# A change to a kernel

A Trainium2 kernel in Tile. Each change is traced through the code before it is run; then its result is given, and at the end why.

## The reference

~~~python
import jax, jax.numpy as jnp
from jax import lax
import numpy as np
D_MODEL = 1024
BATCH = 1
SEQ = 1024
DEPTH = 2
N_MIXERS = 2
NORM_EPS = 1e-5
DILATED_GROUPS = ((128, 1), (512, 4), (2048, 16))
N_GROUPS = len(DILATED_GROUPS)
ATTN_HEADS = 8
HEAD_DIM = D_MODEL // ATTN_HEADS
ATTN_WIDTH = ATTN_HEADS * HEAD_DIM
ATTN_IN = N_GROUPS * 3 * ATTN_WIDTH
ATTN_BLOCK = 128
ROPE_THETA = 10000.0
GLA_HEADS = 4
GLA_KEY_DIM = D_MODEL // 2
GLA_VAL_DIM = D_MODEL
GLA_DK = GLA_KEY_DIM // GLA_HEADS
GLA_DV = GLA_VAL_DIM // GLA_HEADS
GLA_GATE_RANK = 16
GLA_GATE_NORMALIZER = 16.0
GLA_CHUNK = 64
GLA_IN = 2 * GLA_KEY_DIM + 2 * GLA_VAL_DIM + GLA_GATE_RANK
D_FF = 4 * D_MODEL
kernel_name = "hybrid_dilated_attn_gla_sqrelu"
def rmsnorm(x, w):
    xf = x.astype(jnp.float32)
    y = xf * lax.rsqrt(jnp.mean(xf * xf, axis=-1, keepdims=True) + NORM_EPS)
    return (y * w.astype(jnp.float32)).astype(x.dtype)
def rope_tables(seq_len, dim):
    pos = jnp.arange(seq_len, dtype=jnp.float32)
    inv_freq = ROPE_THETA ** (-jnp.arange(0, dim, 2, dtype=jnp.float32) / dim)
    ang = pos[:, None] * inv_freq[None, :]
    return jnp.cos(ang), jnp.sin(ang)
def apply_rope(t, cos, sin):
    tf = t.astype(jnp.float32)
    half = tf.shape[-1] // 2
    t1, t2 = tf[..., :half], tf[..., half:]
    c = cos[None, :, None, :]
    s = sin[None, :, None, :]
    return jnp.concatenate([t1 * c - t2 * s, t2 * c + t1 * s], axis=-1)
def dilated_group_attention(q, k, v, dil, n_back):
    B, S, H, D = q.shape
    L = S // dil
    def to_res(t):
        return t.reshape(B, L, dil, H, D).transpose(0, 2, 3, 1, 4)
    C = min(ATTN_BLOCK, L)
    nb = -(-L // C)
    Lp = nb * C
    K = n_back + C
    qr = jnp.pad(to_res(q), ((0, 0), (0, 0), (0, 0), (0, Lp - L), (0, 0)))
    qr = qr.reshape(B, dil, H, nb, C, D)
    kv_pad = ((0, 0), (0, 0), (0, 0), (n_back, Lp - L), (0, 0))
    kr = jnp.pad(to_res(k), kv_pad)
    vr = jnp.pad(to_res(v), kv_pad)
    idx = jnp.arange(nb)[:, None] * C + jnp.arange(K)[None, :]
    kb = kr[:, :, :, idx, :]
    vb = vr[:, :, :, idx, :]
    s = jnp.einsum('bzhnqd,bzhnkd->bzhnqk', qr, kb)
    qi = jnp.arange(C)[:, None]
    kj = jnp.arange(K)[None, :]
    rel = qi - kj + n_back
    key_idx = jnp.arange(nb)[:, None, None] * C + kj[None] - n_back
    mask = (rel >= 0) & (rel <= n_back) & (key_idx >= 0)
    s = jnp.where(mask, s, -jnp.inf)
    m = jnp.max(s, axis=-1, keepdims=True)
    p = jnp.exp(s - m)
    l = jnp.sum(p, axis=-1)
    o = jnp.einsum('bzhnqk,bzhnkd->bzhnqd', p, vb) / l[..., None]
    lse = m[..., 0] + jnp.log(l)
    o = o.reshape(B, dil, H, Lp, D)[:, :, :, :L]
    o = o.transpose(0, 3, 1, 2, 4).reshape(B, S, H, D)
    lse = lse.reshape(B, dil, H, Lp)[:, :, :, :L]
    lse = lse.transpose(0, 3, 1, 2).reshape(B, S, H)
    return o, lse
def dilated_attention(h, w_in, w_out):
    B, S, _ = h.shape
    qkv = (h @ w_in).reshape(B, S, N_GROUPS, 3, ATTN_HEADS, HEAD_DIM)
    cos, sin = rope_tables(S, HEAD_DIM)
    outs, lses = [], []
    for g, (window, dil) in enumerate(DILATED_GROUPS):
        q = apply_rope(qkv[:, :, g, 0], cos, sin) * (HEAD_DIM ** -0.5)
        k = apply_rope(qkv[:, :, g, 1], cos, sin)
        v = qkv[:, :, g, 2].astype(jnp.float32)
        o_g, lse_g = dilated_group_attention(q, k, v, dil, window // dil)
        outs.append(o_g)
        lses.append(lse_g)
    alpha = jax.nn.softmax(jnp.stack(lses, axis=0), axis=0)
    o = jnp.sum(alpha[..., None] * jnp.stack(outs, axis=0), axis=0)
    return o.reshape(B, S, ATTN_WIDTH).astype(h.dtype) @ w_out
def gla_mixer(h, w_in, w_gate_up, b_gate, norm_w, w_out):
    B, S, _ = h.shape
    nc = S // GLA_CHUNK
    proj = h @ w_in
    s1 = GLA_KEY_DIM
    s2 = 2 * GLA_KEY_DIM
    s3 = s2 + GLA_VAL_DIM
    s4 = s3 + GLA_VAL_DIM
    q, k, v = proj[..., :s1], proj[..., s1:s2], proj[..., s2:s3]
    g_out, gate_lr = proj[..., s3:s4], proj[..., s4:]
    gk = gate_lr @ w_gate_up + b_gate
    log_a = jax.nn.log_sigmoid(gk.astype(jnp.float32)) / GLA_GATE_NORMALIZER
    def chunked(t, d):
        t = t.astype(jnp.float32).reshape(B, nc, GLA_CHUNK, GLA_HEADS, d)
        return t.transpose(0, 3, 1, 2, 4)
    qc = chunked(q, GLA_DK) * (GLA_DK ** -0.5)
    kc = chunked(k, GLA_DK)
    vc = chunked(v, GLA_DV)
    b = jnp.cumsum(chunked(log_a, GLA_DK), axis=-2)
    b_last = b[..., -1:, :]
    q_t = qc * jnp.exp(b)
    k_t = kc * jnp.exp(-b)
    causal = jnp.tril(jnp.ones((GLA_CHUNK, GLA_CHUNK), dtype=bool))
    A = jnp.where(causal, jnp.einsum('bhncd,bhnsd->bhncs', q_t, k_t), 0.0)
    o_intra = jnp.einsum('bhncs,bhnsv->bhncv', A, vc)
    U = jnp.einsum('bhncd,bhncv->bhndv', kc * jnp.exp(b_last - b), vc)
    decay = jnp.exp(b_last[..., 0, :])
    def step(state, inp):
        u, a = inp
        return a[..., None] * state + u, state
    init = jnp.zeros((B, GLA_HEADS, GLA_DK, GLA_DV), jnp.float32)
    _, s_prev = lax.scan(step, init, (jnp.moveaxis(U, 2, 0), jnp.moveaxis(decay, 2, 0)))
    s_prev = jnp.moveaxis(s_prev, 0, 2)
    o = o_intra + jnp.einsum('bhncd,bhndv->bhncv', q_t, s_prev)
    o = o.transpose(0, 2, 3, 1, 4).reshape(B, S, GLA_HEADS, GLA_DV)
    o = rmsnorm(o, norm_w)
    gate = jax.nn.silu(g_out.astype(jnp.float32)).reshape(B, S, GLA_HEADS, GLA_DV)
    o = (o * gate).reshape(B, S, GLA_VAL_DIM).astype(h.dtype)
    return o @ w_out
def sq_relu_mlp(h, w_up, w_down):
    a = jax.nn.relu(h @ w_up)
    return (a * a) @ w_down
def setup_inputs(seed: int = 0) -> dict:
    key = jax.random.key(seed)
    ks = jax.random.split(key, 16)
    n_attn = (DEPTH + 1) // N_MIXERS
    n_gla = DEPTH // N_MIXERS
    def w(k, shape, fan_in):
        return jax.random.normal(k, shape, jnp.float32) * (fan_in ** -0.5)
    def gain(k, shape):
        return 1.0 + 0.02 * jax.random.normal(k, shape, jnp.float32)
    return {
        "x": jax.random.normal(ks[0], (BATCH, SEQ, D_MODEL), jnp.float32),
        "norm_mix_w": gain(ks[1], (DEPTH, D_MODEL)),
        "norm_mlp_w": gain(ks[2], (DEPTH, D_MODEL)),
        "final_norm_w": gain(ks[3], (D_MODEL,)),
        "attn_w_in": w(ks[4], (n_attn, D_MODEL, ATTN_IN), D_MODEL),
        "attn_w_out": w(ks[5], (n_attn, ATTN_WIDTH, D_MODEL), ATTN_WIDTH),
        "gla_w_in": w(ks[6], (n_gla, D_MODEL, GLA_IN), D_MODEL),
        "gla_w_gate_up": w(ks[7], (n_gla, GLA_GATE_RANK, GLA_KEY_DIM), GLA_GATE_RANK),
        "gla_b_gate": 0.02 * jax.random.normal(ks[8], (n_gla, GLA_KEY_DIM), jnp.float32),
        "gla_norm_w": gain(ks[9], (n_gla, GLA_DV)),
        "gla_w_out": w(ks[10], (n_gla, GLA_VAL_DIM, D_MODEL), GLA_VAL_DIM),
        "mlp_w_up": w(ks[11], (DEPTH, D_MODEL, D_FF), D_MODEL),
        "mlp_w_down": w(ks[12], (DEPTH, D_FF, D_MODEL), D_FF),
    }
def reference(x, norm_mix_w, norm_mlp_w, final_norm_w, attn_w_in, attn_w_out,
              gla_w_in, gla_w_gate_up, gla_b_gate, gla_norm_w, gla_w_out,
              mlp_w_up, mlp_w_down):
    for i in range(DEPTH):
        h = rmsnorm(x, norm_mix_w[i])
        j = i // N_MIXERS
        if i % N_MIXERS == 0:
            x = x + dilated_attention(h, attn_w_in[j], attn_w_out[j])
        else:
            x = x + gla_mixer(h, gla_w_in[j], gla_w_gate_up[j], gla_b_gate[j],
                              gla_norm_w[j], gla_w_out[j])
        h = rmsnorm(x, norm_mlp_w[i])
        x = x + sq_relu_mlp(h, mlp_w_up[i], mlp_w_down[i])
    return rmsnorm(x, final_norm_w)
_drawn_inputs = setup_inputs
def setup_inputs(seed=0):
    import zlib
    import numpy as np
    out = dict(_drawn_inputs(seed))
    spreads = {}
    factors = {'norm_mix_w': 2.924,
     'final_norm_w': 9.054,
     'gla_b_gate': 8.0,
     'gla_norm_w': 20.291,
     'norm_mlp_w': 2.728}
    for name, (base, spread) in spreads.items():
        noise = np.random.default_rng([zlib.crc32(name.encode()), seed]).standard_normal(out[name].shape)
        drawn = base * np.exp(spread * noise) if base else spread * noise
        out[name] = __import__('jax').numpy.asarray(drawn.astype(out[name].dtype))
    for name, factor in factors.items():
        out[name] = (out[name] * factor).astype(out[name].dtype)
    return out
~~~

## The kernel

This version passes the check below. Parts that the changes do not touch are left out, as marked.

~~~python
import math
from collections import deque
from contextlib import ExitStack
import concourse.bass as bass
import concourse.tile as tile
from concourse import mybir
from concourse._compat import with_exitstack
F32 = mybir.dt.float32
F32R = mybir.dt.float32r
BF16 = mybir.dt.bfloat16
U32 = mybir.dt.uint32
AF = mybir.ActivationFunctionType
OP = mybir.AluOpType
# ... lines 14 to 16 left out
P = 128
D = 1024
S = 1024
NB = S // P
KT = D // P
HEADS = 8
HD = 128
# ... lines 24 to 36 left out
def hybrid_trunk(ctx, tc, x, norm_mix, norm_mlp, norm_fin, a_in, a_out, g_in, g_up, g_b, g_nw,
                 g_out, m_up, m_down, tab, msk, gmask, ident_d, out):
    nc = tc.nc
    pe, act, dve, pool, sp = nc.tensor, nc.scalar, nc.vector, nc.gpsimd, nc.sync
    cst = ctx.enter_context(tc.tile_pool(name="cst", bufs=1))
    wk = ctx.enter_context(tc.tile_pool(name="wk", bufs=1))
    psp = ctx.enter_context(tc.tile_pool(name="psp", bufs=8, space=PSUM))
    drp = ctx.enter_context(tc.tile_pool(name="drp", bufs=1, space=DRAM))
# ... lines 45 to 47 left out
    def k4(shape, dt, name):
        return wk.tile(shape, dt, name=name, tag="k4", bufs=25)
    def t2(shape, dt, name):
        return wk.tile(shape, dt, name=name, tag="t2", bufs=8)
    def r6(shape, name):
        return wk.tile(shape, F32, name=name, tag="r6", bufs=1)
    def sm(shape, name):
        return wk.tile(shape, F32, name=name, tag="sm", bufs=19)
    def bank(name):
        return psp.tile([P, 512], F32, name=name, tag="ps", bufs=8)
# ... lines 58 to 88 left out
    class Weights:
# ... lines 90 to 100 left out
        def add(self, src):
            self.slots.append(src)
# ... lines 103 to 109 left out
        def prep(self, eng=pool):
# ... lines 111 to 125 left out
            lo = k4(list(src.shape), F32R, "wlo")
# ... lines 127 to 151 left out
    a_in, a_out, g_in, g_out = a_in[0], a_out[0], g_in[0], g_out[0]
    ident = cst.tile([P, P], F32, name="ident")
# ... lines 154 to 156 left out
        sp.dma_start(t, bass.AP(tensor=row.tensor, offset=row.offset, ap=[[0, P], [1, D]]))
        return t
    def mm3(ps, sh, sl, mh, ml, start, stop):
        pe.matmul(ps, sh, mh, start=start, stop=False)
        pe.matmul(ps, sh, ml, start=False, stop=False)
        pe.matmul(ps, sl, mh, start=False, stop=stop)
    def split(hi, lo, src, on_act=True):
# ... lines 164 to 167 left out
        dve.tensor_tensor(lo, src, hi.bitcast(F32), op=OP.subtract)
# ... lines 169 to 172 left out
        act.activation(t, ss, AF.Ln, scale=scale, bias=eps)
        dve.tensor_scalar(v, ss, scale, EPS, op0=OP.mult, op1=OP.add)
        act.activation(y, t, AF.Exp, scale=-0.5)
# ... lines 176 to 190 left out
    def norm_scale(rows, wbc, step=512, y=None):
        y = row_rstd(rows) if y is None else y
        xn = [k4([P, D], F32, "xn") for _ in rows]
        for c in range(0, D, step):
            sl = slice(c, c + step)
            for i, r in enumerate(rows):
                if wbc is None:
                    dve.tensor_scalar(xn[i][:, sl], r[:, sl], y[:, i:i + 1], None, op0=OP.mult)
                else:
                    dve.scalar_tensor_tensor(xn[i][:, sl], r[:, sl], y[:, i:i + 1], wbc[:, sl], op0=OP.mult, op1=OP.mult)
        return xn
    def transpose_pair(src, hi, lo):
        ps = bank("pT").rearrange("p (k t) -> p k t", k=2)
        for k in range(2):
            for i in range(2):
                pe.transpose(ps[:, k, 128 * i:128 * i + 128], src(k, i), ident)
        split(hi, lo, ps)
    def turn_eight(srcs):
        ps = [bank("pT") for _ in range(2)]
        for n, src in enumerate(srcs):
            for e in range(2):
                k = slice(64 * e, 64 * e + 64)
                pe.transpose(ps[e][:, 64 * n:64 * n + 64], src[k, :], ident[k, k], tile_position=(64 * e, 0))
        return ps
    class Split:
        def __init__(self, hi, lo):
            self.hi, self.lo = hi, lo
        @staticmethod
        def at(tiles, k):
            n = 4 // len(tiles)
            return tiles[k // n][:, k % n, :]
        def parts(self, k):
            return self.at(self.hi, k), self.at(self.lo, k)
    def pieces(c, *sets):
        n = max(len(s) for s in sets)
        sl = slice(256 * c, 256 * c + 256)
        for j in range(n):
            yield tuple(s[j][:, :, sl] if len(s) == n else s[0][:, 2 * j:2 * j + 2, sl] for s in sets)
    class Halves:
        def __init__(self, xs, wbc, up, spill):
            self.xs, self.wbc, self.up, self.spill = xs, wbc, up, spill
            self.xn, self.y = {}, {}
            one = lambda name, dt: [h8([P, 4, 512], dt, name)]
            self.one = one
# ... lines 235 to 238 left out
        def norm(self, p, step=512):
            self.xn[p] = norm_scale([self.xs[p][:, 0, :], self.xs[p][:, 1, :]], self.wbc, step, self.y.pop(p, None))
            if self.spill is not None:
                sp.dma_start(self.spill[256 * p:256 * p + 256, :].rearrange("(i p) d -> p i d", p=P), self.xs[p])
        def turn(self, p, pairs=(0, 2, 1, 3)):
            if p % 2 == 0 and (p // 2, 0) not in self.a:
                for k in range(2):
                    self.a[p // 2, k] = self.one("a", F32)
            xn = self.xn[p]
            if self.wbc is not None:
                for c in range(2):
# ... lines 250 to 252 left out
                    for e, ps in enumerate(turn_eight([xn[i][:, n:n + 128] for n in cols for i in range(2)])):
                        act.activation(dst[:, :, :, e, :], ps.rearrange("p (k i t) -> p k i t", k=4, i=2), AF.Copy)
                return
            for kp in pairs:
                ps = bank("pT").rearrange("p (k t) -> p k t", k=2)
                for k in range(2):
                    for i in range(2):
                        c = 256 * kp + 128 * k
                        pe.transpose(ps[:, k, 128 * i:128 * i + 128], xn[i][:, c:c + 128], ident)
# ... lines 262 to 276 stand in the diff
            ps, s = self.ps[c, kp], self.up.h[("a11", "a12")[c]]
            for k in range(2):
# ... lines 279 to 290 stand in the diff
                h[name] = Split(hi(name + "h", F32R), lo(name + "l", F32R))
            s = h[name]
            for x, t in pieces(c, src, s.hi):
                act.activation(t, x, AF.Copy)
            for x, t, r in pieces(c, src, s.hi, s.lo):
                dve.tensor_tensor(r, x, t.bitcast(F32), op=OP.subtract)
        def combine(self, c, to, x, y, op):
            for t, u, v in pieces(c, to, x, y):
                dve.tensor_tensor(t, u, v, op=op)
        def cut(self, name, c):
            a = self.a
            src = {"a11": a.get((0, 0)), "a12": a.get((0, 1)), "a22": a.get((1, 1)),
                   "s1": getattr(self, "s1", None), "s2": getattr(self, "s2", None),
                   "s3": a.get((1, 0)), "s4": a.get((0, 1))}[name]
            self.split(name, src, c, self.one, self.two if name in ("s2", "s3", "s4") else self.one)
        def sum3(self):
            a = self.a
            for c in range(2):
                self.combine(c, a[1, 0], a[0, 0], a[1, 0], OP.subtract)
        def sum4(self):
            a = self.a
            for c in range(2):
                self.combine(c, a[0, 1], a[0, 1], self.s2, OP.subtract)
        def sum1(self, c):
            if c == 0:
                self.s1, self.s2 = self.two("s1", F32), self.two("s2", F32)
            self.combine(c, self.s1, self.a[1, 0], self.a[1, 1], OP.add)
        def sum2(self, c):
            self.combine(c, self.s2, self.s1, self.a[0, 0], OP.subtract)
        def middle(self, tb):
            if tb == 3:
                self.turn(0)
            elif tb == 4:
                self.split("a11", self.a[0, 0], 0, self.one, self.one)
                self.split("a12", self.a[0, 1], 0, self.one, self.one)
            elif tb == 5:
                self.turn(1)
            elif tb == 6:
                self.split("a11", self.a[0, 0], 1, self.one, self.one)
                self.split("a12", self.a[0, 1], 1, self.one, self.one)
            elif tb == 7:
                self.turn(2)
        def after(self, tb):
            up = self.up
            if tb == 7:
                self.sum1(0)
# ... lines 337 to 346 left out
        def finish(self):
            up, a = self.up, self.a
            P1, P2, P6, P5, P7, P4, P3 = range(7)
            def split(name, src, lo):
                for c in range(2):
                    self.split(name, src, c, self.one, lo)
# ... lines 353 to 358 left out
            self.turn(3)
# ... lines 360 to 502 left out
    class Ahead:
# ... lines 504 to 509 left out
        def plan(self, p):
# ... lines 511 to 513 left out
            def load():
                r["x"] = self.raw_tiles()
                for k in range(2):
                    for c, src in self.take(p, k):
                        sp.dma_start(r["x"][k][:, :, c:c + src.shape[-1]], src)
# ... lines 519 to 525 left out
            def cut(hi, lo, src, *stored):
                act.activation(hi, src, AF.Copy)
                def rest():
                    dve.tensor_tensor(lo, src, hi.bitcast(F32), op=OP.subtract)
                    if stored:
                        put(*stored)
                self.behind.append(rest)
            def less(dst, a, b):
                dve.tensor_tensor(dst, a, b, op=OP.subtract)
            def one():
                pair("ah", "al")
                cut(o["ah"][:, 0], o["al"][:, 0], block(0, 0))
                cut(o["ah"][:, 1], o["al"][:, 1], block(1, 0), "ah", "al")
# ... lines 539 to 563 left out
    class Trickle:
# ... lines 565 to 576 left out
        def rows(self, k):
            if k < 0:
                return
            raw, scale = self.raw.pop(k), gnw[:, k % 2:k % 2 + 1]
            both = [k4([P, D], F32R, n) for n in ("whi", "wlo")]
            act.activation(both[0], raw, AF.Copy, scale=scale)
            def rest():
                dve.scalar_tensor_tensor(both[1], raw, scale, both[0].bitcast(F32), op0=OP.mult, op1=OP.subtract)
                for t, to in zip(both, wout[k]):
                    sp.dma_start(to, t.bitcast(F32))
            self.behind.append(rest)
        def plan(self, p):
            r = {}
            def load():
                t = wk.tile([P, 3, 4, DK], F32, name="traw", tag="r6", bufs=1)
                x = t2([P, 4, DK], F32, "traw1")
                r.update(b11=t[:, 0], b12=t[:, 1], b22=t[:, 2], b21=x)
                for n, (k, b) in (("b11", (0, 0)), ("b21", (1, 0)), ("b22", (1, 1)), ("b12", (0, 1))):
                    sp.dma_start(r[n], cols(g_in, 512 * b + DK * p, DK, 4 * k, 4))
            def cut(src, hi, lo, i, j):
                both = k4([P, 2, 4, DK], F32R, "tb")
                h, l = both[:, 0], both[:, 1]
                act.activation(h, r[src], AF.Copy)
                def rest():
                    dve.tensor_tensor(l, r[src], h.bitcast(F32), op=OP.subtract)
                    for t, n, k in ((h, hi, i), (l, lo, j)):
                        sp.dma_start(self.out[p][PARTS.index(n)][:, 512 * k:512 * k + 512]
                                     .rearrange("p (a b) -> p a b", a=4), t.bitcast(F32))
                self.behind.append(rest)
# ... lines 606 to 634 left out
    class Up:
# ... lines 636 to 644 left out
        def load(self, p):
            if p < NP:
                self.raw[p] = [k4([P, 4, 256], F32, "raw") for _ in range(2)]
                for k in range(2):
                    sp.dma_start(self.raw[p][k], cols(self.w, 256 * p, 256, 4 * k, 4))
# ... lines 650 to 659 left out
        def cut(self, hi, lo, src):
            act.activation(hi, src, AF.Copy)
            self.remain(lambda: dve.tensor_tensor(lo, src, hi.bitcast(F32), op=OP.subtract))
        def remain(self, fn):
            fn()
# ... lines 665 to 704 left out
        def product(self, p, s, ks=range(4)):
# ... lines 706 to 713 left out
            first = s in (0, 1, 3, 5)
# ... lines 715 to 747 left out
        def add(self, p, s):
            st = self.st[p]
            if s == 1:
                c = st["c11"] = t2([P, 512], F32, "c11")
                dve.tensor_tensor(c, st["Y"], st["e1"], op=OP.add)
            elif s == 5:
                dve.tensor_tensor(st["rb"][:, 0, :], st["Z"], st["e3"], op=OP.add)
            else:
                c = st["c12"] = t2([P, 512], F32, "c12")
                dve.tensor_tensor(c, st["V"], st["e2"], op=OP.add)
# ... lines 758 to 770 left out
        def sums(self, p):
            st = self.st.pop(p)
            c11, c12, rb = st["c11"], st["c12"], st["rb"]
            s = k4([P, 2, 512], F32, "s12")
            dve.tensor_tensor(s[:, 0, :], rb[:, 0, :], rb[:, 1, :], op=OP.add)
            dve.tensor_tensor(s[:, 1, :], s[:, 0, :], c11, op=OP.subtract)
            self.store(p, 3, s)
            u = k4([P, 2, 512], F32, "s34")
            dve.tensor_tensor(u[:, 0, :], c11, rb[:, 0, :], op=OP.subtract)
            dve.tensor_tensor(u[:, 1, :], c12, s[:, 1, :], op=OP.subtract)
            self.store(p, 5, u)
        def run(self, tail):
# ... lines 783 to 789 left out
            for p in range(3, NP):
                first = 2 if p == 3 else 0
# ... lines 792 to 828 left out
    rscr = drp.tile([S], F32, name="rscr")
# ... lines 830 to 835 left out
    class Values:
# ... lines 837 to 845 left out
        def load(self, n):
            if n >= self.STEPS:
                return
            g, q, m = self.place(n)
            if q == 5:
                return
            k, c = self.BLOCKS[q]
            if q in (1, 2):
                t = self.kept[g, q, m] = k4([P, 2, 512], F32, "kept")
            else:
                t = self.raw[n] = k4([P, 2, 512], F32, "raw")
            sp.dma_start(t, cols(self.w, self.first[g] + 512 * c, 512, 4 * k + 2 * m, 2))
# ... lines 858 to 861 left out
        def total(self, n):
# ... lines 863 to 881 left out
        def rounded(self, n):
            if n not in self.t:
                self.total(n)
            t = self.t.pop(n)
            hi = k4([P, 2, 512], F32R, "dh")
            act.activation(hi, t, AF.Copy)
            self.cut[n] = hi, t
        def remain(self, n):
            hi, t = self.cut[n]
            lo = k4([P, 2, 512], F32R, "dl")
            dve.tensor_tensor(lo, t, hi.bitcast(F32), op=OP.subtract)
            self.cut[n] = hi, lo
        def product(self, n, blocks=range(4), apart=False):
# ... lines 895 to 899 left out
            th, tl = self.cut[n]
# ... lines 901 to 918 left out
        def add(self, name, s, t, g):
            c = self.c.pop((name, t))
            self.total_of(name, s, t, c)
            half, quad = divmod({"c11": 0, "c12": 1, "c21": 2, "c22": 3}[name], 2)
            row = 512 * half + 128 * t
            sp.dma_start(self.put(g)[row:row + 128, 512 * quad:512 * quad + 512], c)
        def total_of(self, name, s, t, c):
            dve.tensor_tensor(c, self.acc[s][t], c, op=OP.add)
        def sums(self, n):
# ... lines 928 to 981 left out
    def at(t, fn, rank=5):
# ... lines 983 to 1007 left out
    scale = HD ** -0.5
    class Attention:
# ... lines 1010 to 1034 left out
        def turn(self, j):
            tile_, row = self.st[j]
            pt = tile_[:, 0, :].rearrange("p (i k) -> p i k", i=2)
            ps = bank("pP")
            n = 0
            for i in range(2):
                for s in range(keys_of(self.g, 2 * j + i)[1]):
                    pe.transpose(ps[:, 128 * n:128 * n + 128], pt[:, i, 128 * s:128 * s + 128], ident)
                    n += 1
            act.activation(tile_[:, 1, :128 * n], ps[:, :128 * n], AF.Copy)
# ... lines 1045 to 1076 left out
    class Classes(Attention):
        def scores(self, j):
# ... lines 1079 to 1081 left out
            for b in range(8):
                for e in range(2):
                    sl = slice(128 * b + 64 * e, 128 * b + 64 * e + 64)
# ... lines 1085 to 1096 left out
        def turn(self, j):
            if j < 3:
                return
            ps = bank("pP")
            for i in range(4):
                sl = slice(128 * i, 128 * i + 128)
                pe.transpose(ps[:, sl], self.pt[:, 0, sl], ident)
            act.activation(self.pt[:, 1, :], ps, AF.Copy)
# ... lines 1105 to 1120 left out
    class Heads(Up):
# ... lines 1122 to 1129 left out
        def load(self, p):
            if p < self.count:
                h, g = divmod(p, NG)
                self.raw[p] = [k4([P, 4, 256], F32, "raw") for _ in range(2)]
                for k in range(2):
                    for b in range(2):
                        sp.dma_start(self.raw[p][k][:, :, 128 * b:128 * b + 128],
                                     self.w[:, 4 * k:4 * k + 4, 3 * g + b, HD * h:HD * h + HD])
        def column(self, p, b, half, bank_, e):
# ... lines 1139 to 1144 left out
            def turn():
                sl = slice(512 * half, 512 * half + 512)
# ... lines 1147 to 1160 left out
        def remain(self, fn):
            if self.behind:
                at(clock[0] + 1, fn, 8)
            else:
                fn()
# ... lines 1166 to 1207 left out
        rows = (h8([P, 4, NG, HD + 2], F32, "rows") if h == HEADS - 1 and half else
                r6([P, 4, NG, HD + 2], "rows"))
# ... lines 1210 to 1224 left out
    def merge_scale(rows, e, t):
        for g in range(NG):
            act.activation(rows[:, t, g, 0:HD], rows[:, t, g, 0:HD], AF.Copy, scale=e[:, t, g:g + 1])
    def merge_join(rows, eng):
        o = t2([P, 4, HD], F32, "om")
        eng.tensor_tensor(o, rows[:, :, 0, 0:HD], rows[:, :, 1, 0:HD], op=OP.add)
        eng.tensor_tensor(o, o, rows[:, :, 2, 0:HD], op=OP.add)
# ... lines 1232 to 1238 left out
    def merges(h, done):
        rows, part = {}, {}
        def load(half):
            rows[half] = merge_load(h, half)
        def start(half):
            part[half] = merge_weights(rows[half])
        def finish(half):
            done(h, half, merge(rows.pop(half), *part.pop(half)))
        return load, start, finish
    oT1 = {}
    def second(n, kp):
        if (n, kp) not in oT1:
            oT1[n, kp] = (k4([P, 2, 512], F32R, "o1h"), k4([P, 2, 512], F32R, "o1l"))
        return oT1[n, kp]
    def t_half1(p, kp, o):
        hi, lo = second(p // 2, kp)
        sl = slice(256 * (p % 2), 256 * (p % 2) + 256)
        transpose_pair(lambda k, i: o[i][:, 128 * k:128 * k + 128], hi[:, :, sl], lo[:, :, sl])
    def t_head(h, half, o):
        kp, k = divmod(h - 4, 2)
        hi, lo = second(half, kp)
        ps = bank("pT")
        for b in range(4):
            pe.transpose(ps[:, 128 * b:128 * b + 128], o[:, b, :], ident)
        split(hi[:, k, :], lo[:, k, :], ps)
# ... lines 1264 to 1276 left out
    def plan_merges(h, c):
        rows, part = {}, {}
        def load(half):
            rows[half] = merge_load(h, half)
        def weigh(half):
            part[half] = merge_weights(rows[half])
        def join(half):
            del part[half]
            merged(h, half, merge_join(rows.pop(half), dve))
        for half in range(2):
# ... lines 1287 to 1289 left out
                t += 9
            at(t + 4, lambda half=half: weigh(half), 9)
            at(t + 5, lambda half=half: merge_shares(rows[half], *part[half]), 9)
            for n in range(4):
                at(t + 6 + n, lambda half=half, n=n: merge_scale(rows[half], part[half][1], n), 9)
            at(t + 10, lambda half=half: join(half), 9)
    vals = RawValues(a_in, [(3 * g + 2) * AW for g in range(NG)], lambda g: vscr[:, g, :])
# ... lines 1297 to 1313 stand in the diff
    vals.load(2)
    vals.load(3)
    for p in range(1, NB // 2):
        for i in range(2):
            load_x0(p, i)
    sp.dma_start(masks[:, 0:256], msk[:, 0:256])
    for e in range(2):
# ... lines 1321 to 1327 stand in the diff
        ss = sums[half] = sm([P, 4], "ss")
        for t in range(4):
            row = x0[2 * half + t // 2][t % 2]
            if t % 2:
                dve.scalar_tensor_tensor(k4([P, D], F32, "junk"), row, 1.0, row, op0=OP.mult, op1=OP.mult,
                                         accum_out=ss[:, t:t + 1])
            else:
# ... lines 1335 to 1349 stand in the diff
    hs.first_high(0, 0)
    hs.first_low(0, 0)
    vals.rounded(2)
    hs.first_high(0, 1)
# ... lines 1354 to 1359 stand in the diff
    squares(0)
    hs.turn(1, (2, 3))
    hs.cut("a12", 1)
    hs.turn(1, (0, 1))
    vals.product(3, [0, 1], True)
    vals.load(4)
# ... lines 1366 to 1384 stand in the diff
    hs.sum1(1)
    vals.remain(5)
    vals.product(3, [2, 3])
    vals.product(4, [0, 1], True)
    hs.cut("s1", 1)
    vals.load(6)
    vals.load(7)
    hs.sum2(0)
    hs.cut("s2", 0)
    vals.product(5, [0, 1], True)
    vals.total(6)
    vals.rounded(6)
    hs.sum2(1)
    vals.remain(6)
    vals.sums(5)
    hs.cut("s2", 1)
# ... lines 1401 to 1403 left out
    hs.sum4()
    vals.product(5, [2, 3], True)
    hs.cut("s4", 0)
    vals.load(9)
    roots(1)
    vals.prep(8)
    hs.cut("s4", 1)
    vals.sums(6)
    vals.load(10)
    vals.product(6)
    hs.sum3()
    vals.sums(7)
# ... lines 1416 to 1418 left out
    for c in range(2):
        hs.cut("s3", c)
    vals.load(12)
    def raw_h8():
        t = h8([P, 2, 4, 256], F32, "praw")
        return [t[:, k] for k in range(2)]
    ahead = Ahead(up_columns(0), raw_h8, wpre[0])
    for n in range(8, vals.STEPS):
# ... lines 1427 to 1432 stand in the diff
            ctab = h8([P, 2, S], F32, "tab")
            sp.dma_start(ctab[:, 0, :], tab[:, 0, :])
            sp.dma_start(ctab[0:64, 1, :], tab[64:128, 1, :])
            sp.dma_start(ctab[64:128, 1, :], tab[0:64, 1, :])
        if n == vals.STEPS - 3:
            rrow = k4([P, S], F32, "rrow")
            sp.dma_start(rrow, bass.AP(tensor=rscr.tensor, offset=rscr.offset, ap=[[0, P], [1, S]]))
            for c in range(2):
                dve.tensor_tensor(ctab[:, c, :], ctab[:, c, :], rrow, op=OP.mult)
# ... lines 1442 to 1449 left out
        vals.sums(n)
# ... lines 1451 to 1453 left out
    for t in range(4):
        vals.add("c21", "B", t, NG - 1)
    class Turned:
        def __init__(self, o, src_x):
            self.o, self.n, self.src_x, self.loaded = o, 0, src_x, set()
            self.xs = [h8([P, 2, D], F32, "xs") for _ in range(4)]
# ... lines 1460 to 1466 left out
        def turn(self, p):
            if self.n == p < 4:
                self.n += 1
                t = self.o[p]
                hi, lo = (t[p // 2][:, :, 256 * (p % 2):256 * (p % 2) + 256].rearrange(
                    "p k (i e t) -> p k i e t", e=2, t=64) for t in self.t)
                for e, ps in enumerate(turn_eight([t[:, i, 128 * k:128 * k + 128] for k in range(4) for i in range(2)])):
                    split(hi[:, :, :, e, :], lo[:, :, :, e, :], ps.rearrange("p (k i t) -> p k i t", k=4, i=2))
    ol = []
    turned = Turned(ol, x[0])
    for p in range(heads.count):
# ... lines 1478 to 1480 left out
        if p == heads.count - 1:
            for k in range(0, KT, 2):
# ... lines 1483 to 1488 left out
            at(c + 8, lambda: turned.turn(0), 7)
            at(c + 9, lambda: (turned.load_x(0), turned.load_x(1)))
            at(c + 11, lambda: turned.turn(1), 7)
# ... lines 1492 to 1497 left out
    def tail():
# ... lines 1499 to 1501 left out
        load, start, finish = merges(HEADS - 1, merged)
        rows = {}
# ... lines 1504 to 1506 left out
        def turn(half, h):
            t_head(h, half, rows[half][:, :, HD * (h - 4):HD * (h - 4) + HD])
# ... lines 1509 to 1513 left out
        for t, half, h in ((10, 0, 4), (12, 0, 5), (14, 0, 6), (22, 1, 4), (24, 1, 5), (26, 1, 6)):
            at(c + t, lambda half=half, h=h: turn(half, h))
        at(c + 16, lambda: (load(0), load(1)), 9)
        for half, t in ((0, 22), (1, 26)):
            at(c + t, lambda half=half: start(half), 9)
        for half, t in ((0, 24), (1, 28)):
# ... lines 1520 to 1522 left out
    def out_proj(layer, wbc_row, o, up):
# ... lines 1524 to 1573 left out
        wbc = load_norm_w(wbc_row)
# ... lines 1575 to 1587 left out
    class Down:
# ... lines 1589 to 1617 left out
        def prep(self, n):
# ... lines 1619 to 1640 left out
            for src in (self.sin.pop(n), t):
                hi, lo = k4([P, 2, 512], F32R, "dh"), k4([P, 2, 512], F32R, "dl")
# ... lines 1643 to 1645 left out
        def product(self, n, blocks=range(4)):
# ... lines 1647 to 1651 left out
            sh, sl, th, tl = self.cut[n]
# ... lines 1653 to 1658 left out
        def add(self, s, half, t, n):
            tb = 4 * half + t
            x = self.xs[tb // 2][:, tb % 2, 512 * n:512 * n + 512]
            dve.tensor_tensor(x, self.acc[s][t], x, op=OP.add)
        def load_x(self, p):
            self.xs[p] = h8([P, 2, D], F32, "xs")
# ... lines 1665 to 1675 left out
        def run(self):
            ADDS = (None, ("B", 0, 0), ("A", 0, 0), ("B", 1, 1), ("A", 0, 1), ("B", 0, 1), ("A", 1, 0))
# ... lines 1678 to 1696 left out
        def rows(self, tb):
            return self.xs[tb // 2][:, tb % 2, :]
        def hook(self, n):
            if n == 40:
                self.wbc = load_norm_w(self.next_norm)
            if self.spill is not None:
                if n == 40:
                    self.keys = Keys()
                    self.halves = Halves(self.xs, self.wbc, self.keys, self.spill)
# ... lines 1706 to 1710 left out
                if n in (45, 46):
                    self.halves.turn(n - 45)
                if n in (46, 47):
                    self.halves.cut("a11", n - 46)
                    self.halves.cut("a12", n - 46)
                if n >= 49:
                    self.keys.fetch(n - 49, "a")
            elif 44 <= n < 48:
                tb = n - 44
                o = k4([P, D], F32, "fin")
                y = row_rstd([self.rows(tb)])
                dve.scalar_tensor_tensor(o, self.rows(tb), y[:, 0:1], self.wbc, op0=OP.mult, op1=OP.mult)
                sp.dma_start(out[0, 128 * tb:128 * tb + 128, :], o)
            elif n >= 52:
                for t in (2 * (n - 52), 2 * (n - 52) + 1):
                    self.fin[t] = (sm([P, 2], "ss"), k4([P, D], F32, "fin"))
                    self.half_out(t, 1)
# ... lines 1728 to 1734 stand in the diff
                dve.tensor_tensor(o[:, sl], r, self.wbc[:, sl], op=OP.mult)
                dve.tensor_scalar(ss[:, 1:2], ss[:, 1:2], 1.0 / D, EPS, op0=OP.mult, op1=OP.add)
        def run_end(self):
            if self.spill is not None:
                for p in range(2):
                    for n in range(53, 56):
                        self.product(n, [2 * p, 2 * p + 1])
                    for t in range(2 * p, 2 * p + 2):
                        self.add("B", 1, t, 0)
# ... lines 1744 to 1747 left out
            def root(t):
                ss = self.fin[t][0]
                v, y, r = chain[t] = tuple(sm([P, 1], n) for n in "vyt")
                act.activation(r, ss[:, 0:1], AF.Ln, scale=1.0 / D, bias=ss[:, 1:2])
                dve.tensor_scalar(v, ss[:, 0:1], 1.0 / D, ss[:, 1:2], op0=OP.mult, op1=OP.add)
                act.activation(y, r, AF.Exp, scale=-0.5)
            def small(t):
                v, y, r = chain.pop(t)
                dve.scalar_tensor_tensor(r, y, y, v, op0=OP.mult, op1=OP.mult)
                dve.tensor_scalar(r, r, -0.5, 1.5, op0=OP.mult, op1=OP.add)
                dve.tensor_tensor(y, y, r, op=OP.mult)
                return y
            def upper(t, y):
                o = self.fin[t][1][:, 512:]
                act.activation(o, o, AF.Copy, scale=y)
# ... lines 1763 to 1777 stand in the diff
                root(t)
            y = small(3)
            upper(3, y)
            lower(3, y)
    def mlp(i, up, next_norm, spill):
        d = Down(i, next_norm, spill)
# ... lines 1784 to 1790 left out
    def gate_loads():
        sp.dma_start(gm, gmask)
        sp.dma_start(bgate, g_b[0].rearrange("(h p) -> p h", p=P))
        low["raw"] = t2([P, KT, RANK], F32, "lraw")
        sp.dma_start(low["raw"], cols(g_in, 3072, RANK))
        low["up"] = t2([P, 512], F32, "gup")
        for i in range(6):
            sp.dma_start(low["up"][RANK * i:RANK * i + RANK, :], g_up[0])
    def gate_weights():
        gc = low["gc"] = wk.tile([P, 1024], F32R, name="gc", tag="r6", bufs=1)
        up = low.pop("up")
        act.activation(gc[:96, 0:512], up[:96, :], AF.Copy)
        dve.tensor_tensor(gc[32:64, 0:512], up[32:64, :], gc[32:64, 0:512].bitcast(F32), op=OP.subtract)
# ... lines 1804 to 1806 left out
        def thrice(dst, src):
# ... lines 1808 to 1810 left out
            act.activation(dst[:, :, :, :RANK], src, AF.Copy)
            dve.tensor_tensor(dst[:, :, :, RANK:], src, dst[:, :, :, :RANK].bitcast(F32), op=OP.subtract)
        raw = low.pop("raw")
        low["w"] = k4([P, KT, 96], F32R, "lw")
        thrice(low["w"], raw)
        d = t2([P, 4, RANK], F32, "ld")
        dve.tensor_tensor(d, raw[:, 4:, :], raw[:, :4, :], op=OP.subtract)
        low["wd"] = t2([P, 4, 96], F32R, "lwd")
        thrice(low["wd"], d)
    class Keys(Up):
        def __init__(self):
            self.ahead, self.count = wpre[2], GH
            self.h = {}
            self.raw, self.part, self.t, self.st = {}, {}, {}, {}
        def keep(self, p, b, half, x, y):
            c = t2([P, 512], F32, "qk")
# ... lines 1827 to 1835 left out
        def add(self, p, s):
            st = self.st[p]
            if s == 1:
                self.keep(p, 0, 0, st["Y"], st["e1"])
            elif s == 5:
                self.keep(p, 0, 1, st["Z"], st["e3"])
            else:
                self.keep(p, 1, 0, st["V"], st["e2"])
    up = Up(0)
    out_proj(0, norm_mlp[0], turned, up)
    halves = mlp(0, up, norm_mix[1], xscr)
# ... lines 1847 to 1850 left out
        ps = bank("pl")
# ... lines 1852 to 1861 left out
        ps = bank("pg")
# ... lines 1863 to 1865 left out
    class Gate:
        def __init__(self, h, half, z=None):
            self.h, self.half, self.z = h, half, z
            self.d = dec[h][:, :, 4 * half:4 * half + 4]
        def load(self):
            self.qk = k4([P, 2, 512], F32, "qk2")
            sp.dma_start(self.qk, qks[self.h][self.half])
        def first(self):
# ... lines 1874 to 1928 left out
    class Silu:
        def __init__(self, i, q):
            self.at = lambda t: t[256 * i:256 * i + 256, 512 * q:512 * q + 512].rearrange("(b p) c -> p b c", p=P)
        def load(self):
            self.z = k4([P, 2, 512], F32, "gz")
            sp.dma_start(self.z, self.at(zscr))
        def first(self):
# ... lines 1936 to 1958 left out
        def add(self, name, s, t, g):
            if g == 0:
                return Values.add(self, name, s, t, g)
            c = self.c.pop((name, t))
            half, quad = divmod({"c11": 0, "c12": 1, "c21": 2, "c22": 3}[name], 2)
            if (quad, half) not in self.V:
                self.V[quad, half] = h8([P, 4, 512], F32, "V")
            dve.tensor_tensor(self.V[quad, half][:, t, :], self.acc[s][t], c, op=OP.add)
# ... lines 1967 to 1969 left out
    for n, (h, half) in enumerate(((0, 1), (1, 1), (0, 0), (1, 0))):
# ... lines 1971 to 1977 left out
    for t, h, half in ((0, 2, 1), (2, 3, 1), (3, 2, 0), (10, 3, 0)):
# ... lines 1979 to 1982 left out
    class Pair:
# ... lines 1984 to 2013 left out
        def turn(self, j):
            if j == 0:
                self.kd = [k4([P, NB, DK], F32, "kd") for _ in range(2)]
            for i in range(2):
                pk = bank("pk").rearrange("p (b d) -> p b d", d=DK)
                for n in range(4):
                    pe.transpose(pk[:, n, :], self.kT[i][:, 4 * j + n, :], ident)
                act.activation(self.kd[i][:, 4 * j:4 * j + 4, :], pk, AF.Copy)
# ... lines 2022 to 2074 left out
    one, two = Pair(0), Pair(2)
# ... lines 2076 to 2117 left out
    def turn(p):
        ol[p] = one.y.pop(p)
        turned.turn(p)
    def t_y(p):
        t = two.y.pop(p)
        for kp in range(2):
# ... lines 2124 to 2157 left out
    up = Up(1)
# ... lines 2159 to 2197 left out
~~~

## The check

Each version is built for the chip and then run in the instruction-level simulator with its race detector on. The run must end, and the outputs must be finite and agree with the reference within bounds. A version can fail by a data race, a semaphore race, a deadlock, NaN or inf, wrong values, a read of memory that it has not written, or a refusal by the build. The simulator fills memory that was never written with NaN and refuses most reads of bytes that still belong to an earlier tile. Tile gives a tile its slot at its first write; tiles of one tag take their slots in the order in which the code first writes them, while other ready work may be reordered; a deadlock over slots is found when the kernel is built.

## Change 1, to the kernel above

~~~diff
--- before.py
+++ after.py
@@ -262,15 +262,16 @@
                 dst = self.a[p // 2, kp // 2][0][:, 2 * (kp % 2):2 * (kp % 2) + 2, 256 * (p % 2):256 * (p % 2) + 256]
                 for k in range(2):
                     act.activation(dst[:, k, :], ps[:, k, :], AF.Copy, scale=self.wcol[:, 2 * kp + k:2 * kp + k + 1])
-        def first_turn(self, c):
+        def first_turn(self, c, kps=(0, 1)):
             name = ("a11", "a12")[c]
-            self.a[0, c] = self.one("a", F32)
-            self.up.h[name] = Split(self.one(name + "h", F32R), self.one(name + "l", F32R))
+            if kps[0] == 0:
+                self.a[0, c] = self.one("a", F32)
+                self.up.h[name] = Split(self.one(name + "h", F32R), self.one(name + "l", F32R))
             self.ps = getattr(self, "ps", {})
-            for kp in range(2):
+            for kp in kps:
                 ps = self.ps[c, kp] = bank("pT").rearrange("p (k t) -> p k t", k=2)
-                for k in range(2):
-                    for i in range(2):
+                for i in range(2):
+                    for k in range(2):
                         col = 512 * c + 256 * kp + 128 * k
                         pe.transpose(ps[:, k, 128 * i:128 * i + 128], self.xn[0][i][:, col:col + 128], ident)
         def first_high(self, c, kp):
@@ -279,12 +280,16 @@
                 n = 2 * kp + k
                 act.activation(s.hi[0][:, n, :256], ps[:, k, :], AF.Copy, scale=self.wcol[:, 4 * c + n:4 * c + n + 1])
         def first_low(self, c, kp):
-            ps, s, a = self.ps.pop((c, kp)), self.up.h[("a11", "a12")[c]], self.a[0, c]
+            ps, s = self.ps[c, kp], self.up.h[("a11", "a12")[c]]
             for k in range(2):
                 n = 2 * kp + k
-                dve.tensor_scalar(a[0][:, n, :256], ps[:, k, :], self.wcol[:, 4 * c + n:4 * c + n + 1], None, op0=OP.mult)
-            sl = slice(2 * kp, 2 * kp + 2)
-            dve.tensor_tensor(s.lo[0][:, sl, :256], a[0][:, sl, :256], s.hi[0][:, sl, :256].bitcast(F32), op=OP.subtract)
+                dve.scalar_tensor_tensor(s.lo[0][:, n, :256], ps[:, k, :], self.wcol[:, 4 * c + n:4 * c + n + 1],
+                                         s.hi[0][:, n, :256].bitcast(F32), op0=OP.mult, op1=OP.subtract)
+        def first_keep(self, c, kp):
+            ps, a = self.ps.pop((c, kp)), self.a[0, c]
+            for k in range(2):
+                n = 2 * kp + k
+                act.activation(a[0][:, n, :256], ps[:, k, :], AF.Copy, scale=self.wcol[:, 4 * c + n:4 * c + n + 1])
         def split(self, name, src, c, hi, lo):
             h = self.up.h
             if name not in h:
@@ -1297,17 +1302,19 @@
     warm = t2([P, 512], F32, "warm")
     dve.memset(warm, 0.0)
     ps = bank("pw")
-    for n in range(3):
-        pe.matmul(ps, warm[:, :128], warm, start=True, stop=True)
-    wcol = sm([P, KT], "wcol")
+    for n in (512, 256):
+        pe.matmul(ps[:, :n], warm[:, :128], warm[:, :n], start=True, stop=True)
     x0 = [[k4([P, D], F32, "x0") for _ in range(2)] for _ in range(NB // 2)]
-    def load_x0(p, i, sl=slice(0, D)):
-        sp.dma_start(x0[p][i][:, sl], x[0, 256 * p + 128 * i:256 * p + 128 * i + 128, sl])
+    def load_x0(p, i, sl=slice(0, D), eng=sp):
+        eng.dma_start(x0[p][i][:, sl], x[0, 256 * p + 128 * i:256 * p + 128 * i + 128, sl])
+    wrow = t2([P, 512], F32, "wrow")
     load_x0(0, 0, slice(512, D))
+    load_x0(0, 1, slice(512, D), act)
     sp.dma_start(ident, ident_d)
-    load_x0(0, 1, slice(512, D))
-    sp.dma_start(wcol, norm_mix[0].rearrange("(k p) -> p k", p=P))
-    vals.load(0)
+    sp.dma_start(wrow[:KT, :P], norm_mix[0].rearrange("(k p) -> k p", p=P))
+    t = vals.raw[0] = k4([P, 2, 512], F32, "raw")
+    for k in range(2):
+        sp.dma_start(t[:, k, :], a_in[512 + 128 * k:640 + 128 * k, vals.first[0] + 512:vals.first[0] + 1024])
     vals.load(1)
     for i in range(2):
         load_x0(0, i, slice(0, 512))
@@ -1321,7 +1328,7 @@
         k = slice(64 * e, 64 * e + 64)
         sp.dma_start(masks[k, 256:320], msk[k, 128 + 64 * e:192 + 64 * e])
     hs = Halves(None, None, vals, None)
-    hs.wcol = wcol
+    wcol = hs.wcol = sm([P, KT], "wcol")
     hs.xn = dict(enumerate(x0))
     sums = {}
     def squares(half):
@@ -1335,15 +1342,29 @@
                 act.activation(t2([P, D], BF16, "junk"), row, AF.Square, accum_out=ss[:, t:t + 1])
     def roots(half):
         y = vals.roots[half] = rstd_of(sums[half], 4, 1.0 / D)
-        sp.dma_start(rscr[512 * half:512 * half + 512].rearrange("(t p) -> p t", p=P), y)
-    hs.first_turn(1)
+    def spread(half):
+        ps = bank("pT")
+        pe.transpose(ps[:4, :P], vals.roots[half], ident)
+        t = t2([P, 512], F32, "rrow")
+        act.activation(t[:4, :P], ps[:4, :P], AF.Copy)
+        sp.dma_start(rscr[512 * half:512 * half + 512].rearrange("(t p) -> t p", p=P), t[:4, :P])
+    ps = bank("pT")
+    pe.transpose(ps[:, :KT], wrow[:KT, :P], ident[:KT, :KT])
+    act.activation(wcol, ps[:, :KT], AF.Copy)
+    hs.first_turn(1, (0,))
+    th = k4([P, 2, 512], F32R, "dh")
+    vals.cut[0] = th, vals.raw.pop(0)
+    dve.tensor_copy(th[:, 0, :], vals.cut[0][1][:, 0, :])
     hs.first_high(1, 0)
+    act.activation(th[:, 1, :], vals.cut[0][1][:, 1, :], AF.Copy)
+    hs.first_turn(1, (1,))
     hs.first_low(1, 0)
-    vals.rounded(0)
+    vals.remain(0)
     hs.first_high(1, 1)
-    vals.remain(0)
+    vals.rounded(1)
+    hs.first_keep(1, 0)
     hs.first_low(1, 1)
-    vals.rounded(1)
+    hs.first_keep(1, 1)
     vals.remain(1)
     vals.product(0, [0, 1], True)
     hs.first_turn(0)
@@ -1354,6 +1375,8 @@
     vals.remain(2)
     hs.first_low(0, 1)
     vals.rounded(3)
+    hs.first_keep(0, 0)
+    hs.first_keep(0, 1)
     vals.remain(3)
     vals.product(1, [0, 1], True)
     vals.product(2, [0, 1], True)
@@ -1366,19 +1389,22 @@
     vals.load(5)
     hs.cut("a11", 1)
     roots(0)
-    vals.product(0, [2, 3])
+    vals.product(0, [2], True)
+    hs.turn(2, (0, 2))
+    vals.product(0, [3], True)
+    hs.turn(2, (1, 3))
     vals.sums(2)
+    hs.sum1(0)
     vals.product(1, [2, 3])
+    hs.cut("s1", 0)
     vals.sums(4)
+    hs.turn(3)
+    spread(0)
+    vals.total(4)
+    vals.rounded(4)
+    vals.sums(3)
     squares(1)
-    hs.turn(2)
-    hs.sum1(0)
-    hs.cut("s1", 0)
     vals.product(2, [2, 3])
-    vals.total(4)
-    hs.turn(3)
-    vals.sums(3)
-    vals.rounded(4)
     vals.total(5)
     vals.remain(4)
     vals.rounded(5)
@@ -1427,6 +1453,8 @@
         if n == 9:
             for c in range(2):
                 hs.cut("a22", c)
+        if n == 14:
+            spread(1)
         if n >= 10:
             ahead.step()
         if n == vals.STEPS - 4:
@@ -1728,7 +1756,7 @@
         def half_out(self, t, n):
             ss, o = self.fin[t]
             sl = slice(512 * n, 512 * n + 512)
-            r = self.rows(4 + t)[:, sl]
+            r = self.rows(4 + t)[:, sl] if n else self.acc["B"][t]
             junk = t2([P, 512], F32, "junk")
             act.activation(junk, r, AF.Square, accum_out=ss[:, n:n + 1])
             if n:
@@ -1763,15 +1791,16 @@
                 (sp if t < 3 else act).dma_start(out[0, 512 + 128 * t:640 + 128 * t, 512:], o)
             def lower(t, y):
                 o = self.fin.pop(t)[1][:, :512]
-                dve.scalar_tensor_tensor(o, self.rows(4 + t)[:, :512], y, self.wbc[:, :512], op0=OP.mult, op1=OP.mult)
+                dve.scalar_tensor_tensor(o, self.acc["B"][t], y, self.wbc[:, :512], op0=OP.mult, op1=OP.mult)
                 sp.dma_start(out[0, 512 + 128 * t:640 + 128 * t, :512], o)
+            for t in range(4):
+                dve.tensor_tensor(self.acc["B"][t], self.acc["B"][t], self.rows(4 + t)[:, :512], op=OP.add)
             for t in range(4):
                 self.product(54, [t])
                 self.product(55, [t])
                 if t:
                     y = small(t - 1)
                     upper(t - 1, y)
-                self.add("B", 1, t, 0)
                 if t:
                     lower(t - 1, y)
                 self.half_out(t, 0)
~~~

### Trace

1. Hunks in order.
- `first_turn` takes `kps`; it allocates `a[0, c]` and the hi/lo pair only when `kps[0] == 0`, and swaps the k and i loops.
- `first_low` takes lo straight from PSUM. New `first_keep` copies PSUM to `a` and pops `self.ps`.
- Start: two warm matmuls; `wcol` by PE transpose of `wrow`; one x0 load on the act queue; `vals.load(0)` becomes two hand-written DMAs.
- `roots` no longer stores; `spread` transposes and stores to `rscr`.
- `vals.cut[0]` is filled by hand.
- `hs.turn(2)`, `hs.turn(3)`, `sum1(0)`, `squares(1)` move; `spread(1)` runs at n == 14.
- Tail: rows are added into `self.acc["B"][t]` before products 54 and 55; `half_out(t, 0)` and `lower` read `acc["B"][t]`.

2. `first_turn(1, (0,))` allocates `a[0, 1]` and `h["a12"]`; `first_turn(1, (1,))` skips that and adds `ps[1, 1]`. `first_turn(0)` uses both. Every `(c, kp)` gets first_high, first_low and first_keep, and the last pops. Does anyone read `a[0, c]` before the keep? `first_low` no longer does, and `hs.cut("a11", 1)` comes after both keeps. Closed.

3. New `first_low`: in0 is `ps[:, k, :]` in PSUM, in1 is `s.hi` in SBUF, the scalar is an SBUF column. The Trainium skill's PSUM page allows a VectorE instruction one tensor input from PSUM, and here there is one. hi and lo are the rounded value and its remainder as before.

4. `wcol`: `wrow[:KT, :P]` is [8, 128], row k holding norm_mix[128k + p]. Its transpose against `ident[:8, :8]` fills `ps[:, :8]` with element (p, k), which equals the removed `"(k p) -> p k"` load. The activation writes `wcol` before the first `first_high`. Only written bytes of `wrow` are read.

5. `load(n)` was:
`sp.dma_start(t, cols(self.w, self.first[g] + 512 * c, 512, 4 * k + 2 * m, 2))`.
The replacement for n = 0 reads `a_in[512 + 128 * k:640 + 128 * k, vals.first[0] + 512:vals.first[0] + 1024]`. Rows 512..639 and 640..767 mean row tiles 4 and 5, so block k = 1, m = 0. Columns +512..+1023 mean block c = 1. Is `BLOCKS[0]` equal to (1, 1)? The table is not printed; the algorithm around it is.

6. The left factors printed are a12, a11, `s1 = a21 + a22`, `s2 = s1 - a11`, `s4 = a12 - s2`, `s3 = a11 - a21`, a22: Winograd's seven. `first_turn(1)` prepares a12 before `product(0)`, so n = 0, 1 carry a12 times a block with k = 1. Rows agree. n = 2, 3 take a11, then s1, s2, s4, s3, and a22, cut last.

7. Which column goes with a12? In Winograd's form a12·b21 joins a11·b11 in c11; a22's product enters one output only, in the same column, c21. The swapped form pairs a12 with b22 and makes a22's product enter c22. The code ends with
`vals.add("c21", "B", t, NG - 1)`
and `add` maps "c21" to half 1, quad 0, storing at columns `512 * quad` = 0. The ADDS of `Down` show the same order: ("B", 0, 0), ("A", 0, 0), ("B", 1, 1), ("A", 0, 1), ("B", 0, 1), ("A", 1, 0), then ("B", 1, 0). The first product lands in column block 0.

8. Could a swapped table agree with that? Kept blocks are q = 1 and 2, and q = 5 has no load. With b11 and b12 kept, T1 = b12 - b11 and T3 = T2 - b11 need no further load, which fits the standard order with a22 at q = 6. A swapped table would end on c22. So the printed code calls for block (1, 0), columns first..first + 511.

9. Consequence: raw[0] holds rows 512..767 of b22 while `vals.load(1)` still takes rows 768..1023 by the table. `product(0, ...)` multiplies half of a12's contraction by the wrong 512 columns. The destination is fully written and the source in bounds, so no NaN and no refusal. V of group 0, tokens 0..511, columns 0..511 would be wrong.

10. Hand cut: `th` halves are written by dve and act, then `vals.remain(0)` reads `hi, t = self.cut[0]` and subtracts. `raw.pop(0)` removes what `total(0)` would have taken. Both halves precede the subtraction in code, and Tile orders the accesses.

11. `spread`: `vals.roots[half]` is [128, 4], turned to [4, 128] and stored as "(t p) -> t p", the same DRAM order as before. `roots(0)` precedes `spread(0)` and `roots(1)` precedes n == 14. `rrow` reads `rscr` at `STEPS - 3`; three groups of seven two-step products put that well after 14.

12. Banks: around `hs.turn(2, (0, 2))`, products 0 to 3 on blocks 0 and 1 hold four banks, and block 2 a fifth. The turn's two are transient. After block 3 six are held; `turn(3)` and `spread(0)` cycle over the free ones, each released by an act copy that waits on no later product. At n == 14 part of the release code is left out; no cycle is visible.

13. `hs.turn(2, (0, 2))` allocates `a[1, 0]` and `a[1, 1]`; the second call finds them. `sum1(0)` reads columns 0..255, complete after both calls. `squares(1)` still reads x0 rows before `roots(1)`.

14. Tail: `acc["B"][t] += rows` in place, then products 54 and 55. Does the matmul keep the added value? The Trainium skill's PSUM page says VectorE writes leave the written bits alone and a matmul without the first flag adds where the bit is set. Product 53 and earlier set the bits; flags are in unprinted lines, yet the spill path runs 53..55 in one group. Addition commutes, so the sum is unchanged. The add has one PSUM and one SBUF input; `lower` likewise. Tile serialises same-bank accesses of two engines within one tile.

15. Weighing: everything but the load closes on printed lines or stays benign. The load's column offset disagrees with the order that `"c21"` last and the ADDS table show, and it strikes on every schedule. `BLOCKS` itself is left out, so some doubt remains. The forecast is finite but wrong values.

Verdict before the run: it gives wrong values (chance of passing: 36 in 100).

### Result

The version gave wrong values.

~~~text
output 0 (1, 1024, 1024): relative error 5.366e-01 (under 2e-2 is asked for); farthest at (0, 67, 16): 12.410548210144043 for -30.858901977539062
~~~

## Trying a fix

Steps 6 to 9 found this fault. Relative error 5.366e-01 against 2e-2, farthest at (0, 67, 16), fits them: value rows 0..511 meet b22 instead of b21 for half of the contraction. `BLOCKS` is left out, so block (1, 0) is likely.

~~~diff
--- before.py
+++ after.py
@@ -1315,5 +1315,5 @@
     t = vals.raw[0] = k4([P, 2, 512], F32, "raw")
     for k in range(2):
-        sp.dma_start(t[:, k, :], a_in[512 + 128 * k:640 + 128 * k, vals.first[0] + 512:vals.first[0] + 1024])
+        sp.dma_start(t[:, k, :], a_in[512 + 128 * k:640 + 128 * k, vals.first[0]:vals.first[0] + 512])
     vals.load(1)
     for i in range(2):
~~~

With columns `vals.first[0]` to `vals.first[0] + 511`, step 0 reads the same column block as step 1 and as the c11 term a12·b21 needs. Shapes, tiles and order stay, so no new race or slot demand arises. What remains is that `BLOCKS` is not printed, and that a second fault, in the split `product(0, ...)` calls or the tail sums, could have been hidden by the first; both seem unlikely. Chance of passing: 88 in 100.

The patched version passed the check.

The pass confirms that the column slice was the fault, and with it the block that the try called likely from the left-out `BLOCKS`; the patched version was not run on a chip. The patch cures the fault and gives up nothing: both DMAs of the change stay. Calling `vals.load(0)` again would also mend it, but would take back the split load. The change's other hunks passed together; none was tested alone.

## Why change 1 failed

The rule is that the tile of step 0 must hold its half of the rows of the block that plain a12 multiplies in the seven-product scheme. It comes from the code's algebra: the sums end in `vals.add("c21", "B", t, NG - 1)`, and `add` puts "c21" in column block 0, which pairs a12 with b21.

Before the change `vals.load(0)` and `vals.load(1)` took both halves of the block from one table, so they could not disagree. A chip would read the same wrong columns and give wrong values (not run).

The trace in hindsight. The forecast was right. Steps 5 to 9 decided it: step 5 decoded the rows and columns, steps 6 to 8 matched a12 to b21, and step 9 followed the wrong half to finite wrong values. These steps hold.

Steps 5, 8, 11, 12 and 14 rested on left-out lines: `BLOCKS`, the number of steps, bank release and the matmul flags. In the simulator the pass of the patched version also bears out `spread`, the banks, and the row add into `self.acc["B"][t]` before products 54 and 55, though only together.

To carry over. When a table-driven load is replaced by a hand-written slice, derive both the row block and the column block from the product it feeds, and compare them with the loads that still go through the table. If the table is not printed, use the algebra of the sums and the output blocks.
